# A change to a kernel

A Trainium2 kernel in raw Bass. Each change is traced through the code before it is run; then its result is given, and at the end why.

## The inputs

From the reference program:

~~~python
D_MODEL = 2048
BATCH = 1
SEQ = 256
DEPTH = 1
CHUNK = 64
PLE_DIM = 256
DN_HEADS = 16
DN_HEAD_DIM = 128
DN_WIDTH = DN_HEADS * DN_HEAD_DIM
SHORT_CONV = 4
CONV_CH = D_MODEL
CONV_KERNEL = 31
N_BRANCHES = 2
EPS = 1e-6
IN_SIZES = (3 * DN_WIDTH,
            DN_WIDTH,
            DN_HEADS,
            DN_HEADS,
            2 * CONV_CH,
            CONV_CH,
            N_BRANCHES * D_MODEL)
IN_COLS = sum(IN_SIZES)
N_HEADS = 16
QK_NOPE_DIM = 128
ROPE_DIM = 64
V_HEAD_DIM = 128
Q_LORA_RANK = 512
KV_LORA_RANK = 512
MLA_WIDTH = N_HEADS * V_HEAD_DIM
CONV_WIDTH = D_MODEL
CONV_K = 3
ROPE_THETA = 10000.0
RMS_EPS = 1e-6
BLOCK_Q = 128
IN_SPLIT = [
    Q_LORA_RANK,
    KV_LORA_RANK,
    ROPE_DIM,
    MLA_WIDTH,
    CONV_WIDTH,
    CONV_WIDTH,
    CONV_WIDTH,
    CONV_WIDTH,
    D_MODEL,
    D_MODEL,
]
IN_TOTAL = sum(IN_SPLIT)
_drawn_inputs = setup_inputs
def setup_inputs(seed=0):
    out = dict(first_inputs(seed))
    for name, value in second_inputs(seed + 1).items():
        if name != "x":
            out[name + "_2"] = value
    return out
def setup_inputs(seed=0):
    import zlib
    import numpy as np
    out = dict(_drawn_inputs(seed))
    spreads = {}
    factors = {'b_gate': 8.0,
     'b_dw': 2.892,
     'ln_b': 6.536,
     'pre_norm_g_2': 2.822,
     'q_a_norm_g_2': 8.0,
     'kv_a_norm_g_2': 8.0,
     'post_norm_g_2': 5.432}
    for name, (base, spread) in spreads.items():
        noise = np.random.default_rng([zlib.crc32(name.encode()), seed]).standard_normal(out[name].shape)
        drawn = base * np.exp(spread * noise) if base else spread * noise
        out[name] = __import__('jax').numpy.asarray(drawn.astype(out[name].dtype))
    for name, factor in factors.items():
        out[name] = (out[name] * factor).astype(out[name].dtype)
    return out
~~~

## The kernel

This version passes the check below. Parts that the changes do not touch are left out, as marked.

~~~python
from contextlib import ExitStack
import concourse.bass as bass
from concourse import mybir
ALU = mybir.AluOpType
ACT = mybir.ActivationFunctionType
AX = mybir.AxisListType
F32 = mybir.dt.float32
F32R = mybir.dt.float32r
I32 = mybir.dt.int32
P = 128
TOK = 256
TT = TOK // P
D = 2048
KT = D // P
NB = 512
NJ = D // NB
CT = NB // P
CHUNK_KT = 4
CHUNK = CHUNK_KT * NB
HALF = CHUNK // 2
RAW = 4
HL = 4
LEAD = 3
LO_CREDIT = 2 * RAW
# ... lines 25 to 27 left out
HEADS, DK = 16, 128
SEQ_CHUNK = 64
# ... lines 30 to 35 left out
SHORT = 4
# ... lines 37 to 64 left out
R_DW, R_BDW, R_LNG, R_LNB, R_GPRE, R_GPRE2, R_CW2, R_SC = 0, 31, 32, 33, 34, 35, 36, 40
N_ROWS = R_SC + 3 * SHORT
# ... lines 67 to 77 left out
SMALL_DECAYS, SMALL_MEAN, SMALL_RSTD, SMALL_P = range(1, 5)
ROW_SLOT = P // KT
SLOT_GAINS, SLOT_SC = R_LNG // ROW_SLOT, R_SC // ROW_SLOT
N_GAINS = R_CW2 + 3 - R_LNG
# ... lines 82 to 92 stand in the diff
        self.kn, self.hn, self.bn = len(halves), sum(n for n, _ in halves), blocks
def plan():
    full = (2, HALF)
# ... lines 96 to 121 left out
        for _ in range(iters):
# ... lines 123 to 131 left out
        self.eng, self.sem, self.n = eng, sem, 0
    def inc(self, ins):
        ins.then_inc(self.sem, 1)
        self.n += 1
    def wait(self, lag=0):
# ... lines 137 to 150 left out
def build_layer(nc, t, out):
# ... lines 152 to 154 left out
    def sem(name):
        if name not in sems:
            sems[name] = ctx.enter_context(nc.semaphore(name))
        return sems[name]
    def sb(name, shape, dt=F32, stack=ctx):
        return stack.enter_context(nc.sbuf_tensor(name, shape, dt))
# ... lines 161 to 176 left out
    with ctx:
# ... lines 178 to 185 left out
        ones_mean = sb("ones_mean", [P, P])
        pc = sb("pc", [P, KT, N_ROWS])
        pc2 = sb("pc2", [P, N_ROWS2])
        lnh = sb("lnh", [P, KT, 2])
# ... lines 190 to 204 left out
        w_hi = sb("w_hi", [P, HL, HALF], F32R)
        w_lo = sb("w_lo", [P, HL, HALF], F32R)
# ... lines 207 to 209 left out
        with ExitStack() as st:
# ... lines 211 to 237 left out
            lnsq = s1("lnsq", [P, CT, TOK])
            lnt = s1("lnt", [P, CT, TOK])
            luh, lul = s1("luh", [P, CT, TOK], F32R), s1("lul", [P, CT, TOK], F32R)
            var = s1("var", [P, TT])
            rows = s1("rows", [P, TOK])
# ... lines 243 to 249 stand in the diff
            qtok, qd = s1("qtok", [P, TT, GH, DK]), s1("qd", [P, TT, GH, DK])
            ktok, kb = s1("ktok", [P, TT, GH, DK]), s1("kb", [P, TT, GH, DK])
# ... lines 252 to 314 left out
        acc = ctx.enter_context(nc.psum_tensor("acc", [P, 2, TT, NB], F32))
        X = ctx.enter_context(nc.psum_tensor("aux", [P, 4, NB], F32))
        landed = [sem(f"raw_landed{i}") for i in range(RAW)]
        hi_ready, lo_ready, w_used = sem("hi_ready"), sem("lo_ready"), sem("w_used")
        acc_free = [sem("acc0_free"), sem("acc1_free")]
        def used(ph, hl, i=0):
            return HL + ph.h0 + hl + 1 + i * ph.hn
        def freed(ph, bl, i=0):
            return 2 * ((ph.b0 + bl) // 2) + 2 + i * ph.bn
        block = ctx.enter_context(nc.Block())
        @block.sync
        def _(sp):
            def load(ph, cl, src, i=0, shape=None):
                k = ph.k0 + cl
                if k >= RAW:
                    last = max(h for h, (c, _, _) in enumerate(HALVES) if c == k - RAW)
                    sp.wait_ge(lo_ready, LO_CREDIT + last + 1 + i * ph.hn)
                elif not isinstance(i, int):
                    sp.wait_ge(lo_ready, LO_CREDIT + 2 * (k - RAW) + 1 + i * ph.hn)
# ... lines 334 to 342 left out
            def rows(src):
                return src.rearrange("r (k c) -> (r k) c", c=P)
            def place(r, n):
                slot, at = divmod(r * KT, P)
                return crow[at:at + n * KT, slot]
            for r, name in ((R_GPRE, "g_pre"), (R_LNG, "ln_g"), (R_LNB, "ln_b")):
                sp.dma_start(place(r, 1), rows(t[name])).then_inc(sem("gains_rows_landed"), 16)
            sp.dma_start(place(R_GPRE2, 1), rows(t["pre_norm_g_2"].rearrange("(a n) -> a n", a=1))).then_inc(sem("gains_rows_landed"), 16)
            sp.dma_start(place(R_CW2, TAPS2), rows(t["conv_w_2"])).then_inc(sem("gains_rows_landed"), 16)
# ... lines 352 to 355 left out
            sp.dma_start(place(R_BDW, 1), rows(t["b_dw"])).then_inc(sem("rows_landed"), 16)
# ... lines 357 to 410 left out
        def _(pool):
# ... lines 412 to 471 left out
            def bias(i):
# ... lines 473 to 479 left out
            bias(0)
            c.restart()
            with pool.Fori(0, PH["GLU"].iters) as i:
                gates_out(i)
# ... lines 484 to 493 stand in the diff
            def inverse_norm(i, dst, src, n, post):
                pool.wait_ge(sem("qk_square"), i * 2 + (n + 1))
                c.step()
                c.link(g.tensor_scalar(dcol[:, dst], dcol[:, src], 0.25, EPS, ALU.mult, ALU.add))
                c.link(g.tensor_tensor(dcol[:, dst], dcol[:, dst], neg_half[:, 0:1].to_broadcast([P, TT, GH]), ALU.pow))
# ... lines 499 to 522 left out
            def delta_out(d):
                pool.wait_ge(sem("oT_lo"), 2 * (d + 1))
                for n, tile in ((0, oh), (1, ol)):
                    pool.dma_start(oT_dram[n, bass.ds(d, 1)].rearrange("a p n -> p (a n)"),
                                   tile[:].rearrange("p a b -> p (a b)")).then_inc(sem("oT_out"), 16)
                pool.wait_ge(sem("oT_out"), 32 * (d + 1))
            def reload(src, dst, ph, i, q):
# ... lines 530 to 540 stand in the diff
            c.link(g.memset(uwide[:], 0.0))
            pool.sem_inc(sem("zeros_ready"), 1)
            c.restart()
# ... lines 544 to 632 left out
        def _(act):
            c = Chain(act, sem("act_order"))
            A = nc.scalar.activation
            def split(h, i=0, hn=0, kn=0):
# ... lines 637 to 640 left out
                act.wait_ge(w_used, h + 1 + i * hn)
                nc.scalar.copy(w_hi[:, h % HL, 0:n], raw[:, k % RAW, x * HALF:x * HALF + n]).then_inc(hi_ready, 1)
            def ahead(ph, hl, i=0):
                split(ph.h0 + hl + LEAD, i, ph.hn, ph.kn)
            def sig(ins, name, value):
                ins.then_inc(sem(name), 1)
                act.wait_ge(sem(name), value)
# ... lines 648 to 650 left out
            def x_scaled(q):
                A(xt[:, 0, q * NB:(q + 1) * NB], xt[:, 0, q * NB:(q + 1) * NB], ACT.Copy, scale=stat[:, 2:3]).then_inc(sem("xn0_ready"), 1)
            def stationary_hi(dst, kt, bank, scale_col, tr_sem, tr_value, hi_sem, hi_value):
                act.wait_ge(tr_sem, tr_value)
                c.inc(A(dst[:, kt], X[:, bank, 0:TOK], ACT.Copy, scale=scale_col[0]))
                sig(A(dst[:, kt + 1], X[:, bank, TOK:2 * TOK], ACT.Copy, scale=scale_col[1]), hi_sem, hi_value)
# ... lines 657 to 675 left out
            def decays_exp():
                act.wait_ge(sem("small_done"), SMALL_DECAYS)
# ... lines 678 to 690 left out
            def half_tanh(dst, s, done, name=None, half=lambda n: 0.5):
                act.wait_ge(w_used, done)
                for n in range(TT):
                    ins = A(dst[:, n], acc[:, s, n], ACT.Tanh, scale=half(n))
                    if name is None:
                        ins.then_inc(acc_free[s], 1)
# ... lines 697 to 708 left out
            def gate_tanh(kind, tile, ph, bl, i, value):
                act.wait_ge(acc_free[kind], freed(ph, bl, i))
# ... lines 711 to 732 left out
            with act.Fori(0, ph.iters) as i:
                for hl in range(ph.hn):
                    ahead(ph, hl, i)
                    if hl == 3:
                        act.wait_ge(sem("conv_done"), i + 1)
# ... lines 738 to 742 left out
                    if hl == 24:
                        act.wait_ge(acc_free[1], freed(ph, -1, i))
# ... lines 745 to 747 left out
            for hl in range(ph.hn):
                ahead(ph, hl)
                if hl == 3:
                    act.wait_ge(sem("conv_done"), NJ)
# ... lines 752 to 759 left out
            def z_block(j):
                if j:
                    act.wait_ge(acc_free[1 - j % 2], freed(PH["ZB"], j - 1))
# ... lines 763 to 768 left out
            def z_steps(hl):
                if at_block(hl, 0) is not None:
                    z_block(at_block(hl, 0))
                if at_block(hl, 3) is not None:
                    szT_copy(at_block(hl, 3))
# ... lines 774 to 786 stand in the diff
                        if not first:
                            act.wait_ge(sem(("qT_tr", "kT_tr")[n]), i * 2)
                        c.inc(nc.scalar.copy(dst[:, 0].rearrange("p h d -> p (h d)"), X[:, 2]))
# ... lines 790 to 809 stand in the diff
                            act.wait_ge(sem("tok_tr"), i * 3 + n)
                        sig(A(cth[:].rearrange("p t n -> p (t n)"), cy[:].rearrange("p h n -> p (h n)"), ACT.Tanh, scale=0.5),
# ... lines 812 to 823 left out
            def bank_copies(dst, banks, tr, dv, name, per=2, at=0):
                for x in range(TT):
                    act.wait_ge(sem(tr), dv(per, at + x + 1))
                    sig(nc.scalar.copy(dst[:, x].rearrange("p h d -> p (h d)"), X[:, banks[x]]), name, dv(per, at + x + 1))
            def delta(hl, dv):
# ... lines 829 to 841 left out
                if hl in (18, 20, 22, 24):
                    n = (hl - 18) // 2
                    x, rows = n // 2, slice(n % 2 * SEQ_CHUNK, (n % 2 + 1) * SEQ_CHUNK)
# ... lines 845 to 856 left out
                if hl == 30:
                    act.wait_ge(sem("oT_tr"), dv(1, 1))
                    for q in range(2):
# ... lines 860 to 904 stand in the diff
            c.restart()
            with act.Fori(1, NJ) as i:
# ... lines 907 to 931 left out
            def evac_square(dst, ssq, scratch, ph, bl, i, scale=lambda x: 1.0):
                s = (ph.b0 + bl) % 2
                act.wait_ge(w_used, used(ph, 8 * bl + 7, i))
                for x in range(TT):
                    c.link(A(dst(x), acc[:, s, x], ACT.Copy, scale=scale(x)))
                for x in range(TT):
                    A(scratch(x), dst(x), ACT.Square, accum_out=ssq(x)).then_inc(acc_free[s], 1)
                act.wait_ge(acc_free[s], freed(ph, bl, i))
            act.wait_ge(sem("small_done"), SMALL_P)
# ... lines 941 to 953 left out
            for hl in range(ph.hn):
                ahead(ph, hl)
                if hl % 2:
                    act.wait_ge(w_used, used(ph, hl))
                    for s in range(2):
                        for x in range(TT):
                            nc.scalar.copy(e[:, x, (hl - 1 + s) * NB:(hl + s) * NB], acc[:, s, x]).then_inc(acc_free[s], 1)
            def stationary_block(dst, j, base, scale=lambda kt: 1.0):
                act.wait_ge(sem("op_tr"), base - OP_X1 + j + 1)
                bank0 = 2 * (j % 2)
                for q in range(2):
                    for a in range(2):
                        kt = CT * j + 2 * q + a
# ... lines 967 to 1021 left out
            def heads_evac(dst, bl, i, n=NB):
                act.wait_ge(w_used, used(ph, 2 * bl + 1, i))
                for x in range(TT):
                    nc.scalar.copy(dst(x), acc[:, bl % 2, x, 0:n]).then_inc(acc_free[bl % 2], 1)
# ... lines 1026 to 1029 left out
            with act.Fori(0, ph.iters) as i:
                for hl in range(ph.hn):
# ... lines 1032 to 1051 left out
                    if hl == 16:
                        act.wait_ge(w_used, used(ph, 15, i))
                        for x in range(TT):
                            A(cg[:, x], acc[:, 0, x], ACT.Copy, scale=rstd2(x)).then_inc(acc_free[0], 1)
# ... lines 1056 to 1110 left out
        def _(dve):
# ... lines 1112 to 1114 left out
            def sig(ins, name, value):
                ins.then_inc(sem(name), 1)
                dve.wait_ge(sem(name), value)
# ... lines 1118 to 1128 left out
            def rep(ap, n):
                return ap.unsqueeze(1).to_broadcast([P, n, ap.shape[1]])
# ... lines 1131 to 1135 left out
            def gated(dst, tanh, s, done, free):
                dve.wait_ge(w_used, done)
                for x in range(TT):
                    V.scalar_tensor_tensor(dst(x), tanh(x), 1.0, acc[:, s, x], ALU.add, ALU.mult).then_inc(acc_free[s], 1)
                dve.wait_ge(acc_free[s], free)
            dve.sem_inc(lo_ready, LO_CREDIT)
            c.inc(V.memset(upad[:, :, 0:TAPS - 1], 0.0))
            c.wait()
            dve.sem_inc(sem("conv_done"), 1)
# ... lines 1145 to 1202 left out
            def narrow_copy():
                dve.wait_ge(w_used, used(PH["BA"], 0))
# ... lines 1205 to 1230 left out
            def glu(ph, bl, i, sg_free, value):
                dve.wait_ge(acc_free[0], sg_free)
# ... lines 1233 to 1235 left out
            def gate_bias(kind, ph, bl, i, value):
                dve.wait_ge(sem("bias_landed"), 32 * value)
                dve.wait_ge(w_used, used(ph, 8 * bl + 7, i))
                for x in range(TT):
                    V.tensor_tensor((gtA, gtB)[kind][:, x], acc[:, kind, x], bgt[:, kind, :], ALU.add).then_inc(acc_free[kind], 1)
# ... lines 1241 to 1272 left out
            with dve.Fori(0, ph.iters) as i:
# ... lines 1274 to 1287 left out
                dve.sem_inc(sem("conv_done"), 1)
# ... lines 1289 to 1306 left out
            gate_bias(1, ph, 1, 0, NJ)
            ph = PH["ZB"]
# ... lines 1309 to 1323 stand in the diff
                    z_gate(at_block(hl, 1))
                conv_steps(steps, 16 + hl, 4, 44)
# ... lines 1326 to 1343 stand in the diff
                            c.wait(GH - 1)
                            win, w = cpad[:, h, k:k + TOK], wq4[:, n, h, k:k + 1]
# ... lines 1346 to 1352 left out
                    if hl == silu:
                        dve.wait_ge(sem("cth_ready"), i * 3 + (n + 1))
                        sig(V.scalar_tensor_tensor(flat(cth), flat(cth), 1.0, flat(cy), ALU.add, ALU.mult), "s_ready", i * 3 + (n + 1))
                    if hl == back + 2 and n < 2:
# ... lines 1357 to 1363 stand in the diff
                    dve.sem_inc(sem("kb_ready"), 1)
            def z_silu(ph, i):
                dve.wait_ge(sem("tanh_ready"), i + (TANH_Z + 1))
                gated(lambda x: sz[:, x].rearrange("p h d -> p (h d)"), lambda x: cth[:, x], 1, used(ph, 31, i), freed(ph, 3, i))
            def delta(hl, dv):
# ... lines 1369 to 1415 left out
                for n in range(NCH):
                    x, rows = n // 2, slice(n % 2 * SEQ_CHUNK, (n % 2 + 1) * SEQ_CHUNK)
# ... lines 1418 to 1439 left out
                if hl == 31:
                    for q in range(2):
                        dve.wait_ge(sem("oT_hi"), dv(2, q + 1))
                        sig(V.scalar_tensor_tensor(ol[:, 2 * q:2 * q + 2], X[:, q].rearrange("p (a b) -> p a b", a=2), pc2[:, R2_DN:R2_DN + 1],
                                                   oh[:, 2 * q:2 * q + 2].bitcast(F32), ALU.mult, ALU.subtract), "oT_lo", dv(2, q + 1))
            dve.wait_ge(sem("gate_out"), 32 * NJ)
# ... lines 1446 to 1476 stand in the diff
            c.restart()
            with dve.Fori(1, NJ) as i:
# ... lines 1479 to 1503 left out
            def merged_lo(hi, lo, j, base):
                for q in range(2):
                    dve.wait_ge(sem("m_hi"), 2 * (base + j) + q + 1)
                    kt = slice(CT * j + 2 * q, CT * j + 2 * q + 2)
# ... lines 1508 to 1519 left out
            def mix_gain(j):
                js = slice(j * NB, (j + 1) * NB)
                dve.wait_ge(acc_free[j % 2], freed(PH["MIX"], j))
# ... lines 1523 to 1533 left out
            dve.wait_ge(acc_free[1], freed(ph, NJ - 1))
# ... lines 1535 to 1555 left out
            def ple(j):
                js = slice(j * NB, (j + 1) * NB)
                dve.wait_ge(sem("tanh_ready"), TANH_PLE + j + 1)
                for x in range(TT):
                    V.scalar_tensor_tensor(e[:, x, js], pth[:, x], 1.0, e[:, x, js], ALU.add, ALU.mult).then_inc(acc_free[j % 2], 1)
                dve.wait_ge(acc_free[j % 2], freed(ph, j))
# ... lines 1562 to 1611 left out
            dve.wait_ge(w_used, used(PH["KR"], 0))
# ... lines 1613 to 1640 left out
            with dve.Fori(0, ph.iters) as i:
                for hl in range(ph.hn):
# ... lines 1643 to 1645 left out
                    if hl == 5:
                        dve.wait_ge(acc_free[1], freed(ph, 1, i))
# ... lines 1648 to 1670 left out
                    if hl == 24:
                        dve.wait_ge(acc_free[0], freed(ph, 4, i))
                        dve.wait_ge(w_used, used(ph, 23, i))
                        for x in range(TT):
                            V.scalar_tensor_tensor(cg[:, x], acc[:, 1, x], rstd2(x), cg[:, x], ALU.mult, ALU.mult).then_inc(acc_free[1], 1)
# ... lines 1676 to 1688 left out
                dve.wait_ge(w_used, used(ph, 39, i))
                for x in range(TT):
                    V.scalar_tensor_tensor(zs[:, x], acc[:, 1, x], rstd2_squared(x), zs[:, x], ALU.mult, ALU.mult).then_inc(acc_free[1], 1)
# ... lines 1692 to 1740 left out
            def out_gain(j):
                js = slice(j * NB, (j + 1) * NB)
                dve.wait_ge(acc_free[j % 2], freed(PH["OUT"], j))
# ... lines 1744 to 1753 left out
            dve.wait_ge(acc_free[1], freed(ph, NJ - 1))
# ... lines 1755 to 1763 left out
        def _(pe):
            T = nc.tensor
            r1, r2 = (r1h, r1l), (r2h, r2l)
            def gemm(ph, hl, i, ops, kt0, bl, start, stop, n=NB, off=0, kts=2):
                h, b = ph.h0 + hl, ph.b0 + bl
                s = b % 2
                pe.wait_ge(lo_ready, LO_CREDIT + h + 1 + i * ph.hn)
                if start and b >= 2:
                    pe.wait_ge(acc_free[s], 2 * (b // 2) + i * ph.bn)
                for k in range(kts):
                    at = slice(k * NB + off, k * NB + off + n)
                    for x in range(TT):
                        xs_ = slice(x * P, (x + 1) * P)
                        for m, (a, w) in enumerate(((ops[0], w_hi), (ops[0], w_lo), (ops[1], w_hi))):
                            ins = T.matmul(acc[:, s, x, 0:n], a[:, kt0 + k, xs_], w[:, h % HL, at],
                                           start=start and k == 0 and m == 0, stop=stop and k == kts - 1 and m == 2)
                ins.then_inc(w_used, 1)
# ... lines 1781 to 1786 stand in the diff
                    cols_ = slice(kt * n, (kt + 1) * n)
                    for m, (a, w) in enumerate(((ops[0], w_hi), (ops[0], w_lo), (ops[1], w_hi))):
                        ins = T.matmul(X[0:n, bank, 0:TOK], w[:, ph.h0 % HL, cols_], a[:, kt, :],
                                       start=kt == 0 and m == 0, stop=kt == KT - 1 and m == 2)
                ins.then_inc(w_used, 1)
# ... lines 1792 to 1795 left out
            def channels_first(src, bank):
                for a in range(CT):
                    for x in range(TT):
                        ins = T.transpose(X[:, bank + a // 2, (a % 2) * TOK + x * P:(a % 2) * TOK + (x + 1) * P],
                                          src(x, a), ident[:])
                return ins
            def cols(tile):
                return lambda x, a: tile[:, x, a * P:(a + 1) * P]
            pe.sem_inc(w_used, HL)
# ... lines 1805 to 1807 left out
            T.transpose(X[:, 3, 0:n], crow[0:n, SLOT_GAINS], ident[0:n, 0:n]).then_inc(sem("rows_tr"), 1)
# ... lines 1809 to 1819 left out
            def rows_transposed():
# ... lines 1821 to 1825 left out
                T.transpose(X[:, 1, P:P + n], crow[0:n, SLOT_SC + 1], ident[0:n, 0:n]).then_inc(sem("rows_tr"), 1)
            def log_decays():
                pe.wait_ge(sem("mask_ready"), MASK_TRI)
                pe.wait_ge(sem("prep_ready"), PREP_GLOG)
                for x in range(TT):
                    T.matmul(X[:, 3, 64 + x * HEADS:64 + (x + 1) * HEADS], tri_incl[:], glog[:, x], start=True, stop=True)
                    T.matmul(X[:, 3, 96 + x * HEADS:96 + (x + 1) * HEADS], same[:], glog[:, x], start=True, stop=True)
                    for n in range(2):
                        at = 128 + (2 * x + n) * HEADS
                        ins = T.matmul(X[:, 3, at:at + HEADS], half_ones[:, n, :], glog[:, x], start=True, stop=True)
                ins.then_inc(sem("small_done"), 1)
            def u_transposed(ph, i):
                pe.wait_ge(acc_free[1], freed(ph, -1, i))
                channels_first(cols(u), 0).then_inc(sem("uT_tr"), 1)
# ... lines 1840 to 1870 left out
            def z_transposed(j):
                pe.wait_ge(acc_free[j % 2], freed(PH["ZB"], j))
                channels_first(cols(sz0), 2).then_inc(sem("zT_tr"), 1)
            for hl in range(ph.hn):
# ... lines 1875 to 1893 stand in the diff
                        for x in range(TT):
                            for h in range(GH):
                                ins = T.transpose(X[:, 2 + x, h * DK:(h + 1) * DK], pf[:, h * TOK + x * P:h * TOK + (x + 1) * P], ident[:])
# ... lines 1897 to 1907 left out
            def per_head_tr(bank, src, name=None):
                for x, h in PAIRS:
                    ins = T.transpose(X[:, bank + x, h * P:(h + 1) * P], src[:, x, h], ident[:])
                    if name is not None and h == GH - 1:
                        ins.then_inc(sem(name), 1)
                return ins
            def delta(hl, dv, i=None):
                if hl == 0:
                    pe.wait_ge(sem("kb_ready"), dv(1, 1))
                    per_head_tr(0, ktok, "kT_tr")
                    pe.wait_ge(sem("vb_ready"), dv(1, 1))
                    per_head_tr(2, kb).then_inc(sem("kbT_tr"), 1)
                if hl == 1:
                    pe.wait_ge(sem("kT_ready"), dv(2, 2))
                    pe.wait_ge(sem("gm_ready"), dv(1, 1))
                    T.matmul(X[:, 0], strict_lo[:], gm[:].rearrange("p t h i -> p (t h i)"), start=True, stop=True).then_inc(sem("decay_done"), 1)
# ... lines 1924 to 1938 left out
                for l in range(LEVELS):
# ... lines 1940 to 1945 left out
                        per_chunk(0, rows_of(bf), rows_of(tinv)).then_inc(sem("lx_done"), 1)
                    if hl == 6 + 2 * l:
# ... lines 1948 to 1955 stand in the diff
                    pe.wait_ge(sem("inv_ready"), dv(LEVELS, LEVELS))
                    pe.wait_ge(sem("k_scaled"), dv(1, 1))
                    for x, h in PAIRS:
                        ins = T.matmul(X[:, x, h * P:(h + 1) * P], uwide[:, x, h], vb[:, x, h], start=True, stop=True)
# ... lines 1960 to 1965 left out
                for n in range(NCH):
                    x, rows = n // 2, slice(n % 2 * SEQ_CHUNK, (n % 2 + 1) * SEQ_CHUNK)
# ... lines 1968 to 1973 left out
                    if hl == 17 + 2 * n:
# ... lines 1975 to 1984 left out
                        if n < NCH - 1:
                            for h in range(GH):
                                ins = T.matmul(X[:, 0, hs[h]], ke[rows, x, h], us[rows, x, h], start=True, stop=True)
                            ins.then_inc(sem("scan_done"), 1)
                if hl == 29:
# ... lines 1990 to 2007 stand in the diff
                    ins.then_inc(sem("small_done"), 1)
                own(ph, hl, 0)
# ... lines 2010 to 2016 stand in the diff
                        pe.wait_ge(sem("uw_ready"), dv(4, 4))
                    if hl == 25:
# ... lines 2019 to 2028 left out
            def merged_tr(tile, j, base):
                pe.wait_ge(sem("m_ready"), base + j + 1)
                channels_first(cols(tile), 0).then_inc(sem("m_tr"), 1)
# ... lines 2032 to 2042 left out
            ins.then_inc(sem("small_done"), 1)
# ... lines 2044 to 2052 left out
            for hl in range(ph.hn):
                n, kt = divmod(hl, 2)
                pe.wait_ge(lo_ready, LO_CREDIT + ph.h0 + hl + 1)
                for s in range(2):
                    if kt == 0:
                        pe.wait_ge(acc_free[s], 2 * ((ph.b0 + 2 * n + s) // 2))
# ... lines 2059 to 2062 left out
                ins.then_inc(w_used, 1)
            def operand_tr(tile, base, j):
# ... lines 2065 to 2067 left out
                channels_first(lambda x, a: tile[:, x, j * NB + a * P:j * NB + (a + 1) * P], 2 * (j % 2)).then_inc(sem("op_tr"), 1)
# ... lines 2069 to 2088 left out
            for hl in range(ph.hn):
# ... lines 2090 to 2098 left out
                if hl == 3:
                    pe.wait_ge(sem("op_ready"), OP_LAT - OP_X1 + 1)
                    channels_first(cols(qa_t), 0).then_inc(sem("op_tr"), 1)
            pe.wait_ge(sem("op_ready"), OP_LAT - OP_X1 + 2)
            pe.wait_ge(sem("krT_ready"), 1)
            channels_first(cols(kva_t), 2).then_inc(sem("op_tr"), 1)
# ... lines 2105 to 2107 left out
            with pe.Fori(0, ph.iters) as i:
                for hl in range(ph.hn):
                    if hl < 8:
                        bl, q = divmod(hl, 2)
# ... lines 2112 to 2116 left out
                    if hl == 5:
                        pe.wait_ge(acc_free[0], freed(ph, 0, i))
                        pe.wait_ge(acc_free[1], freed(ph, 1, i))
# ... lines 2120 to 2129 left out
                    if hl == 9:
                        pe.wait_ge(acc_free[0], freed(ph, 2, i))
                        pe.wait_ge(acc_free[1], freed(ph, 3, i))
# ... lines 2133 to 2161 left out
                    if hl == 25:
                        pe.wait_ge(acc_free[1], freed(ph, 5, i))
                        channels_first(cols(cg), 0).then_inc(sem("u2_tr"), 1)
                    if hl == 39:
                        pe.wait_ge(acc_free[1], freed(ph, 7, i))
                        channels_first(cols(zs), 2).then_inc(sem("bz_tr"), 1)
# ... lines 2168 to 2215 left out
~~~

## The check

Each version is built for the chip and then run in the instruction-level simulator with its race detector on. The run must end, and the outputs must be finite and agree with the reference within bounds. A version can fail by a data race, a semaphore race, a deadlock, NaN or inf, wrong values, a read of memory that it has not written, or a refusal by the build. The simulator fills memory that was never written with NaN and refuses most reads of bytes that still belong to an earlier tile.

## Change 1, to the kernel above

~~~diff
--- before.py
+++ after.py
@@ -82,11 +82,8 @@
 SLOTS = SLOT_SC + 2
 AT_ROWS2 = N_ROWS % ROW_SLOT * KT
 R2_QA, R2_KV, R2_DN, N_ROWS2 = 0, 4, 8, 9
-OWN = ((8, 9, 10, (11, 14), 15, 16), (16, 18, 19, (20, 22), 23, 24), (24, 25, 26, (27, 29), 30, 31))
-OWN_BANKS = (2, 2, 0)
-LN_MEAN = 29
-LN_NORM = (6, 7, 8, 9)
-LN_VALUE, LN_SILU, LN_SPLIT = (7, 12, 17, 22), (11, 16, 21, 26), (13, 18, 23, 28)
+OWN = ((8, (10, 13), 14, 16), (16, (18, 21), 22, 23), (24, (25, 28), 29, 30))
+LN_TANH, LN_SILU, LN_HI, LN_LO = (12, 16, 20, 24), (13, 17, 21, 25), (14, 18, 22, 26), (15, 19, 23, 27)
 class Phase:
     def __init__(self, k0, h0, b0, iters, halves, blocks):
         self.k0, self.h0, self.b0, self.iters = k0, h0, b0, iters
@@ -243,7 +240,6 @@
             rdiag = s1("rdiag", [P, TT, P])
         with ExitStack() as st:
             s1 = lambda n, shape, dt=F32: sb(n, shape, dt, st)
-            praw = s1("praw", [P, TT, NB])
             cpad = s1("cpad", [P, GH, SHORT - 1 + TOK])
             cy = s1("cy", [P, GH, TOK])
             cth = s1("cth", [P, TT, NB])
@@ -484,10 +480,36 @@
                 pool.wait_ge(sem("gate_out"), 32 * i + 32)
                 bias(i + 1)
             gates_out(3)
+            q4 = lambda q: y[:, CT * q:CT * (q + 1)]
+            row4 = rows[:].unsqueeze(1).to_broadcast([P, CT, TOK])
+            pool.wait_ge(sem("rows_ready"), 1)
+            pool.wait_ge(sem("conv_done"), NJ + 1)
+            for q in range(NJ):
+                g.tensor_tensor(q4(q), q4(q), row4, ALU.subtract).then_inc(sem("ln_centered"), 1)
             rsqrt(var[:], var[:], 1.0, sem("square_ready"), SQ_LN)
-            def ln_out(q):
+            def ln_value(q):
+                if q:
+                    pool.wait_ge(sem("ln_silu"), q)
+                for a in range(CT):
+                    kt = CT * q + a
+                    ins = g.tensor_scalar(lnsq[:, a], y[:, kt], pc[:, kt, R_LNG:R_LNG + 1], pc[:, kt, R_LNB:R_LNB + 1], ALU.mult, ALU.add)
+                    if a < CT - 1:
+                        c.inc(ins)
+                    else:
+                        ins.then_inc(sem("ln_value"), 1)
+            pool.wait_ge(sem("rows_ready"), 2)
+            pool.wait_ge(sem("ln_centered"), NJ)
+            for q in range(NJ):
+                g.tensor_tensor(q4(q), q4(q), row4, ALU.mult).then_inc(sem("ln_norm"), 1)
+                if q == 0:
+                    pool.wait_ge(sem("ln_norm"), 1)
+                    ln_value(0)
+            pool.wait_ge(sem("ln_norm"), NJ)
+            for q in range(NJ):
                 pool.wait_ge(sem("ln_silu"), q + 1)
                 g.tensor_tensor(lnt[:], lnt[:], szT[:, CT * q:CT * (q + 1)], ALU.mult).then_inc(sem("ln_out"), 1)
+                if q < NJ - 1:
+                    ln_value(q + 1)
                 pool.wait_ge(sem("ln_lo"), q + 1)
                 for n, tile in ((0, luh), (1, lul)):
                     pool.dma_start(uT_dram[n, q], tile[:].rearrange("p a b -> p (a b)")).then_inc(sem("uT_out"), 16)
@@ -530,11 +552,7 @@
                 pool.wait_ge(w_used, used(ph, ph.hn - 7 + 2 * q, i))
                 for n, r in enumerate(dst):
                     pool.dma_start(r[:, CT * q:CT * (q + 1), :].rearrange("p a b -> p (a b)"), src[n, q]).then_inc(sem(f"operand_landed{q}"), 16)
-            ln_out(0)
-            ln_out(1)
             columns_q(0)
-            ln_out(2)
-            ln_out(3)
             columns_k(0, True)
             pool.wait_ge(sem("uT_out"), 32 * NJ)
             c.inc(g.memset(qkT[:], 0.0))
@@ -774,13 +792,10 @@
             for hl in range(ph.hn):
                 ahead(ph, hl)
                 z_steps(hl)
-                if hl == LN_MEAN + 1:
-                    act.wait_ge(sem("small_done"), SMALL_MEAN)
-                    sig(nc.scalar.copy(rows[:], X[:, 0, 0:TOK]), "rows_ready", 1)
             def z_steps_end(hl):
                 z_steps(PH["ZB"].hn + hl)
             def own(ph, hl, i, first):
-                for n, (evac, _, pad, (_, conv_end), silu, back) in enumerate(OWN):
+                for n, (evac, (conv, conv_end), silu, back) in enumerate(OWN):
                     if hl == back + 1 and n < 2:
                         dst = (qtok, ktok)[n]
                         act.wait_ge(sem("tok_tr"), i * 3 + (n + 1))
@@ -790,20 +805,13 @@
                         sig(nc.scalar.copy(dst[:, 1].rearrange("p h d -> p (h d)"), X[:, 3]), "tok_ready", i * 2 + (n + 1))
                         sig(A(cy[:].rearrange("p h n -> p (h n)"), dst[:].rearrange("p t h d -> p (t h d)"), ACT.Square),
                             "qk_sq", i * 2 + (n + 1))
-                for n, (evac, _, pad, (_, conv_end), silu, back) in enumerate(OWN):
+                for n, (evac, (conv, conv_end), silu, back) in enumerate(OWN):
                     if hl == evac:
-                        if n or not first:
-                            act.wait_ge(sem("ch_tr"), i * 3 + n)
                         act.wait_ge(w_used, used(ph, 8 * n + 7, i))
-                        for x in range(TT):
-                            nc.scalar.copy(praw[:, x], acc[:, n % 2, x]).then_inc(acc_free[n % 2], 1)
-                    if hl == pad:
-                        act.wait_ge(sem("ch_tr"), i * 3 + (n + 1))
                         act.wait_ge(sem("conv4_done"), i * 3 + (n + 1))
-                        b = OWN_BANKS[n]
-                        c.inc(nc.scalar.copy(cpad[:, 0:2, SHORT - 1:], X[:, b].rearrange("p (a b) -> p a b", a=2)))
-                        sig(nc.scalar.copy(cpad[:, 2:4, SHORT - 1:], X[:, b + 1].rearrange("p (a b) -> p a b", a=2)),
-                            "cpad_ready", i * 3 + (n + 1))
+                        for q in range(2):
+                            nc.scalar.copy(cpad[:, 2 * q:2 * q + 2, SHORT - 1:],
+                                           acc[:, n % 2, q].rearrange("p (a b) -> p a b", a=2)).then_inc(acc_free[n % 2], 1)
                     if hl == silu:
                         act.wait_ge(sem("conv4_done"), i * 3 + (n + 2))
                         if n or not first:
@@ -860,45 +868,43 @@
                         sig(A(oh[:, 2 * q:2 * q + 2], X[:, q].rearrange("p (a b) -> p a b", a=2), ACT.Copy, scale=pc2[:, R2_DN:R2_DN + 1]),
                             "oT_hi", dv(2, q + 1))
             ph = PH["QKVZ"]
-            def ln_value(q, n):
-                if n == 0:
-                    act.wait_ge(sem("ln_norm"), q + 1)
-                    if q:
-                        act.wait_ge(sem("ln_silu"), q)
-                if n == 2 and q:
+            def ln_values(q):
+                act.wait_ge(sem("ln_norm"), q + 1)
+                if q:
                     act.wait_ge(sem("ln_lo"), q)
-                for a in (2 * n % CT, 2 * n % CT + 1):
+                for a in range(CT):
                     kt = CT * q + a
-                    if n < 2:
-                        ins = A(lnsq[:, a], y[:, kt], ACT.Identity, scale=pc[:, kt, R_LNG:R_LNG + 1], bias=pc[:, kt, R_LNB:R_LNB + 1])
+                    ins = A(lnt[:, a], y[:, kt], ACT.Tanh, scale=lnh[:, kt, 0:1], bias=lnh[:, kt, 1:2])
+                    if a < CT - 1:
+                        c.inc(ins)
                     else:
-                        ins = A(lnt[:, a], y[:, kt], ACT.Tanh, scale=lnh[:, kt, 0:1], bias=lnh[:, kt, 1:2])
-                    ins.then_inc(sem("ln_value"), 1)
-            def ln_square(q, tile):
-                act.wait_ge(sem("ln_centered"), q + 1)
-                if q >= 2:
-                    act.wait_ge(sem("ln_sq_used"), q - 1)
-                sig(A(tile[:].rearrange("p a b -> p (a b)"), y[:, CT * q:CT * (q + 1)].rearrange("p a b -> p (a b)"), ACT.Square), "ln_sq", q + 1)
+                        ins.then_inc(sem("ln_value"), 1)
             for hl in range(ph.hn):
                 ahead(ph, hl)
                 if hl < 4:
                     z_steps_end(hl)
                 own(ph, hl, 0, True)
-                if hl < 2:
-                    ln_square(2 * hl, lnsq)
-                    ln_square(2 * hl + 1, lnt)
-                if hl == 5:
+                if hl == 2:
+                    act.wait_ge(sem("small_done"), SMALL_MEAN)
+                    sig(nc.scalar.copy(rows[:], X[:, 0, 0:TOK]), "rows_ready", 1)
+                if hl == 11:
                     act.wait_ge(sem("small_done"), SMALL_RSTD)
+                    act.wait_ge(sem("ln_centered"), NJ)
                     sig(nc.scalar.copy(rows[:], X[:, 1, 0:TOK]), "rows_ready", 2)
-                if hl in LN_SPLIT:
-                    q = LN_SPLIT.index(hl)
+                if 4 <= hl < 4 + NJ:
+                    q = hl - 4
+                    act.wait_ge(sem("ln_centered"), q + 1)
+                    if q:
+                        act.wait_ge(sem("ln_sq_used"), q)
+                    sig(A(lnsq[:].rearrange("p a b -> p (a b)"), y[:, CT * q:CT * (q + 1)].rearrange("p a b -> p (a b)"), ACT.Square), "ln_sq", q + 1)
+                if hl in LN_TANH:
+                    ln_values(LN_TANH.index(hl))
+                if hl in LN_HI:
+                    q = LN_HI.index(hl)
                     act.wait_ge(sem("ln_out"), q + 1)
                     if q:
                         act.wait_ge(sem("uT_out"), 32 * q)
                     sig(nc.scalar.copy(luh[:].rearrange("p a b -> p (a b)"), lnt[:].rearrange("p a b -> p (a b)")), "ln_hi", q + 1)
-                for q, at in enumerate(LN_VALUE):
-                    if at <= hl < at + 4:
-                        ln_value(q, hl - at)
             values(0)
             z_tanh(ph, 0)
             act.wait_ge(sem("uT_out"), 32 * NJ)
@@ -1309,15 +1315,6 @@
             def z_gate(j):
                 dve.wait_ge(sem("tanh_ready"), TANH_ZB + j + 1)
                 gated(lambda x: sz0[:, x], lambda x: th0[:, x], j % 2, used(PH["ZB"], 8 * j + 7), freed(PH["ZB"], j))
-            q4 = lambda tile, q: tile[:, CT * q:CT * (q + 1)]
-            row4 = rep(rows[:], CT)
-            def ln_centered(q):
-                dve.wait_ge(sem("rows_ready"), 1)
-                V.tensor_tensor(q4(y, q), q4(y, q), row4, ALU.subtract).then_inc(sem("ln_centered"), 1)
-            def ln_norm(q):
-                dve.wait_ge(sem("rows_ready"), 2)
-                dve.wait_ge(sem("ln_centered"), NJ)
-                V.tensor_tensor(q4(y, q), q4(y, q), row4, ALU.mult).then_inc(sem("ln_norm"), 1)
             for hl in range(ph.hn):
                 ahead(ph, hl)
                 if at_block(hl, 1) is not None:
@@ -1326,18 +1323,15 @@
                 if 16 + hl == 44:
                     c.wait()
                     dve.sem_inc(sem("conv_done"), 1)
-                if hl == LN_MEAN + 2:
-                    ln_centered(0)
-                    ln_centered(1)
             c.restart()
             ph = PH["QKVZ"]
             def own(ph, hl, i):
                 if hl == 0:
                     for n in range(3):
                         c.link(V.tensor_copy(wq4[:, n], pc[:, bass.ds(i * GH, GH), R_SC + n:N_ROWS:3]))
-                for n, (_, _, _, (conv, conv_end), silu, back) in enumerate(OWN):
+                for n, (_, (conv, conv_end), silu, back) in enumerate(OWN):
                     if hl == conv:
-                        dve.wait_ge(sem("cpad_ready"), i * 3 + (n + 1))
+                        dve.wait_ge(acc_free[n % 2], freed(ph, n, i))
                     if conv <= hl <= conv_end:
                         steps, m = [(k, h) for k in range(SHORT) for h in range(GH)], conv_end - conv + 1
                         for k, h in steps[16 * (hl - conv) // m:16 * (hl - conv + 1) // m]:
@@ -1357,7 +1351,7 @@
                         dve.wait_ge(sem("qk_sq"), i * 2 + (n + 1))
                         sig(V.tensor_reduce(col(8 + n), cy[:].rearrange("p a n -> p (a n)").rearrange("p (m d) -> p m d", d=DK), AX.X, ALU.add),
                             "qk_square", i * 2 + (n + 1))
-                if hl == 31:
+                if hl == 30:
                     dve.wait_ge(sem("cols_ready"), i + 1)
                     c.link(V.tensor_tensor(th(ktok), th(ktok), over(col(2), DK), ALU.mult))
                     c.link(V.tensor_tensor(th(kb), th(ktok), over(col(3), DK), ALU.mult))
@@ -1446,31 +1440,27 @@
             dve.wait_ge(sem("mask_ready"), MASK_LVL)
             c.link(V.memset(cpad[:, :, 0:SHORT - 1], 0.0))
             dve.sem_inc(sem("conv4_done"), 1)
+            q4 = lambda tile, q: tile[:, CT * q:CT * (q + 1)]
             for hl in range(ph.hn):
                 ahead(ph, hl)
-                if hl == 0:
-                    ln_centered(2)
-                    ln_centered(3)
                 if hl == 1:
                     z_gate(NJ - 1)
                 own(ph, hl, 0)
-                if hl == 2:
+                if hl == 8:
                     dve.wait_ge(sem("ln_sq_used"), NJ)
                     sig(V.tensor_copy(var[:], X[:, 0:TT, 0]), "square_ready", SQ_LN)
-                if hl == 4:
+                if hl == 9:
                     dve.wait_ge(sem("rstd_ready"), RSTD_LN)
                     for x in range(TT):
                         c.inc(V.tensor_scalar(rdiag[:, x], ident[:], var[:, x:x + 1], float(D), ALU.mult, ALU.mult))
                     c.wait()
                     dve.sem_inc(sem("rdiag_ready"), 1)
-                if hl in LN_NORM:
-                    ln_norm(LN_NORM.index(hl))
                 if hl in LN_SILU:
                     q = LN_SILU.index(hl)
-                    dve.wait_ge(sem("ln_value"), 2 * CT * (q + 1))
+                    dve.wait_ge(sem("ln_value"), 2 * (q + 1))
                     sig(V.scalar_tensor_tensor(lnt[:], lnt[:], 1.0, lnsq[:], ALU.add, ALU.mult), "ln_silu", q + 1)
-                if hl in LN_SPLIT:
-                    q = LN_SPLIT.index(hl)
+                if hl in LN_LO:
+                    q = LN_LO.index(hl)
                     dve.wait_ge(sem("ln_hi"), q + 1)
                     sig(V.tensor_tensor(lul[:], lnt[:], luh[:].bitcast(F32), ALU.subtract), "ln_lo", q + 1)
             z_silu(ph, 0)
@@ -1781,6 +1771,25 @@
             def model_half(ph, hl, i, ops, hl0=0, bl0=0):
                 bl, q = divmod(hl - hl0, 8)
                 gemm(ph, hl, i, ops, 2 * q, bl0 + bl, q == 0, q == 7)
+            def channel_half(ph, hl, i, ops):
+                bl, q = divmod(hl, 8)
+                h, b = ph.h0 + hl, ph.b0 + bl
+                s = b % 2
+                pe.wait_ge(lo_ready, LO_CREDIT + h + 1 + i * ph.hn)
+                if q == 0:
+                    pe.wait_ge(acc_free[s], 2 * (b // 2) + i * ph.bn)
+                for k in range(2):
+                    for a in range(CT):
+                        at = slice(k * NB + a * P, k * NB + (a + 1) * P)
+                        for m, (r, w) in enumerate(((ops[0], w_hi), (ops[1], w_hi), (ops[0], w_lo))):
+                            ins = T.matmul(acc[:, s, a // 2, a % 2 * TOK:(a % 2 + 1) * TOK], w[:, h % HL, at], r[:, 2 * q + k],
+                                           start=q == 0 and k == 0 and m == 0 and a % 2 == 0, stop=q == 7 and k == 1 and m == 2 and a % 2 == 1)
+                ins.then_inc(w_used, 1)
+            def heads_half(ph, hl, i, ops):
+                if hl < 8 * 3:
+                    channel_half(ph, hl, i, ops)
+                else:
+                    model_half(ph, hl, i, ops)
             def narrow(ph, ops, n, bank):
                 pe.wait_ge(lo_ready, LO_CREDIT + ph.h0 + 1)
                 for kt in range(KT):
@@ -1875,19 +1884,9 @@
                 model_half(ph, hl, 0, r1)
                 if at_block(hl, 2) is not None:
                     z_transposed(at_block(hl, 2))
-                if hl == LN_MEAN:
-                    pe.wait_ge(sem("conv_done"), NJ + 1)
-                    for kt in range(KT):
-                        ins = T.matmul(X[:, 0, 0:TOK], ones_mean[:], y[:, kt], start=kt == 0, stop=kt == KT - 1)
-                    ins.then_inc(sem("small_done"), 1)
             ph = PH["QKVZ"]
             def own(ph, hl, i):
-                for n, (_, to_channels, _, _, _, back) in enumerate(OWN):
-                    if hl == to_channels:
-                        pe.wait_ge(acc_free[n % 2], freed(ph, n, i))
-                        if n == 1:
-                            pe.wait_ge(sem("tok_ready"), i * 2 + 1)
-                        channels_first(cols(praw), OWN_BANKS[n]).then_inc(sem("ch_tr"), 1)
+                for n, (_, _, _, back) in enumerate(OWN):
                     if hl == back:
                         pe.wait_ge(sem("s_ready"), i * 3 + (n + 1))
                         pf = cth[:].rearrange("p a b -> p (a b)")
@@ -1948,8 +1947,6 @@
                         pe.wait_ge(sem("xs_ready"), dv(LEVELS, l + 1))
                         ins = per_chunk(0, rows_of(xs), rows_of(uinv))
                         if l < LEVELS - 1:
-                            if hl == 10 and i is not None:
-                                pe.wait_ge(sem("cpad_ready"), i * 3 + 1)
                             ins = per_chunk(2, rows_of(uinv), rows_of(xs))
                         ins.then_inc(sem("ly_done"), 1)
                 if hl == 15:
@@ -1990,18 +1987,23 @@
                     pe.wait_ge(sem("o_gated"), dv(1, 1))
                     channels_first(lambda x, a: otok[:, x, a], 0).then_inc(sem("oT_tr"), 1)
             for hl in range(ph.hn):
-                model_half(ph, hl, 0, r1)
+                heads_half(ph, hl, 0, r1)
                 if hl == 2:
                     z_transposed(NJ - 1)
-                if hl < 2:
-                    for q, tile in ((2 * hl, lnsq), (2 * hl + 1, lnt)):
-                        pe.wait_ge(sem("ln_sq"), q + 1)
-                        for x in range(TT):
-                            for a in range(CT):
-                                ins = T.matmul(X[:, x, 0:1], tile[:, a, x * P:(x + 1) * P], ones_mean[:, 0:1],
-                                               start=q == 0 and a == 0, stop=q == NJ - 1 and a == CT - 1)
-                        ins.then_inc(sem("ln_sq_used"), 1)
-                if hl == 4:
+                if hl == 1:
+                    pe.wait_ge(sem("conv_done"), NJ + 1)
+                    for kt in range(KT):
+                        ins = T.matmul(X[:, 0, 0:TOK], ones_mean[:], y[:, kt], start=kt == 0, stop=kt == KT - 1)
+                    ins.then_inc(sem("small_done"), 1)
+                if 4 <= hl < 4 + NJ:
+                    q = hl - 4
+                    pe.wait_ge(sem("ln_sq"), q + 1)
+                    for x in range(TT):
+                        for a in range(CT):
+                            ins = T.matmul(X[:, x, 0:1], lnsq[:, a, x * P:(x + 1) * P], ones_mean[:, 0:1],
+                                           start=q == 0 and a == 0, stop=q == NJ - 1 and a == CT - 1)
+                    ins.then_inc(sem("ln_sq_used"), 1)
+                if hl == 10:
                     pe.wait_ge(sem("rdiag_ready"), 1)
                     for x in range(TT):
                         ins = T.matmul(X[:, 1, x * P:(x + 1) * P], ones_mean[:], rdiag[:, x], start=True, stop=True)
@@ -2010,7 +2012,7 @@
             for i in range(1, NJ):
                 dv = lambda per, n: (i - 1) * per + n
                 for hl in range(ph.hn):
-                    model_half(ph, hl, i, r1)
+                    heads_half(ph, hl, i, r1)
                     if hl == 9:
                         pe.wait_ge(sem("inv_ready"), dv(LEVELS, 2))
                     if hl == 16:
~~~

### Trace

1. Hunks in order.
   - `OWN` shrinks to (evac, (conv, conv_end), silu, back), and the LN schedules become `LN_TANH`, `LN_SILU`, `LN_HI`, `LN_LO`.
   - `praw` (4 KiB per partition) leaves the second stack.
   - Pool takes over centering, normalising and the affine `ln_value`, and `columns_q(0)` now follows all of LN.
   - ACT loses the mean copy in ZB. It evacuates `acc` straight into `cpad` and does tanh, squares (`lnsq` only) and the `rows` copies.
   - DVE drops centering and norm, waits on `acc_free` for the conv, and scales k at hl 30.
   - PE gains `channel_half` for hl < 24 and loses `ch_tr`; the mean moves to QKVZ hl 1, squares to hl 4..7, rstd to hl 10.

2. `channel_half` layout. Stationary is `w[:, h % HL, at]`, 128x128; moving is `r[:, 2*q+k]`, 128x256. Output partitions are the channels of group a, at `acc[:, s, a // 2, a % 2 * TOK...]`. For a = 0..3 that is bank 0 cols 0-255, bank 0 cols 256-511, bank 1 cols 0-255, bank 1 cols 256-511. ACT reads `acc[:, n % 2, q]` split `(a b)` with a=2 into `cpad[:, 2q:2q+2, 3:]`, so head 2q+a matches. The three products are hi·hi, lo·hi and hi·lo, as in `gemm`. Float32r weights as stationary already appear in `narrow`.

3. Do two groups in one bank destroy each other? At q=0, k=0, a=0, m=0, start is set and clears the bits of the whole bank. a=0 then finishes m=1 and 2. a=1, m=0 has no start, finds clear bits and overwrites, and later matmuls add. The Trainium skill's PSUM page gives exactly this idiom (first_mm only on the first matmul in the bank, disjoint columns). a=2 starts the other bank. No second start falls inside the block, so this closes.

4. `acc_free` counts. Two evacuation copies per block give two increments, and `freed(ph, n, i)` is 2*((b0+n)//2)+2+i*bn. PE waits 2*(b//2)+i*bn at q=0, as in `gemm`. Block 2 (hl 16) needs the evacuation of block 0, done at ACT hl 8; block 3 (hl 24) needs that of block 1, at ACT hl 16. DVE at hl 10 waits for the value of block 0; the next increments of that semaphore need PE block 2. The two sets cannot mix.

5. `cpad` reuse. Evac n waits `conv4_done >= 3i+n+1`. The initial `sem_inc` gives 1 and each conv adds one, so i=0, n=1 needs 2 (conv 0, ending hl 13), and i=1, n=0 needs 4 (three convs). DVE's `acc_free` wait covers both copies. Conv start and ACT evac hl are 10/8, 18/16, 25/24, so there is no cycle.

6. `cy`: does conv 1 at hl 18 overwrite the square before it is reduced? ACT squares into `cy` at hl 17. DVE reduces at `hl == back + 2` = 18 inside n=0 and waits by `sig`; only then does the same loop reach n=1's conv. For n=1, back+2 = 25 equals conv 2's start and the order is the same. ACT at hl 24 runs the square loop ahead of the evac loop. Closed.

7. Banks 2 and 3 without the `tok_ready` wait. PE's second `back` (hl 23) waits `s_ready` 3i+2. That needs `cth_ready` from ACT hl 22, after ACT passed `tok_ready` at hl 17. Third `back` (hl 30) needs `s_ready` 3i+3 through ACT hl 29, after the copy of hl 24. The removed `cpad_ready` wait at hl 10 protected the removed transposes in bank 2. The kept wait at hl 16, `uw_ready` dv(4,4), stands ahead of the first `back`. Some scan lines are left out; the old code already wrote banks 2/3 at hl 16, 18 and 24.

8. Mean and variance. PE hl 1 waits `conv_done` NJ+1, which DVE posts in ZB at hl 28. ACT hl 2 copies X bank 0 to `rows`. Pool subtracts after `rows_ready` 1, which also orders it after PE's read of `y`. ACT hl 4+q waits `ln_centered` q+1 and `ln_sq_used` q; PE hl 4+q waits `ln_sq` q+1. Is bank 0 written while ACT still reads it? ACT waits for its own copy before the first square, so no. DVE hl 8 reads X after `ln_sq_used` 4; Pool computes rsqrt; DVE hl 9 builds `rdiag`; PE hl 10 writes bank 1; ACT hl 11 copies it after `ln_centered` 4, so the old `rows` is no longer read. No cycle.

9. Pool multiply. It waits `rows_ready` 2 and `ln_centered` 4. ACT's squares of `y` precede `rows_ready` 2. `ln_value(0)` follows a wait on `ln_norm` 1, and later `ln_value(q+1)` follows `ln_norm` 4. PE's last reads of `lnsq` precede `rdiag_ready`, hence `rows_ready` 2.

10. `ln_value` has two producers; could two increments from one satisfy `2*(q+1)`? For q=0, Pool's second increment needs `ln_silu` 1, and ACT's second sits behind `ln_silu` 1 and `ln_lo` 1. Both follow DVE's wait for 2. For q=3 the wait of 8 meets exactly 4+4. Only the last of four instructions signals. ScalarE is strict FIFO per the skill. For Pool, the GPSIMD page has each core finish its share of N before N+1, with completion joining all cores, so the last op covers the first three. Closed.

11. LN buffers over q=1. ACT hl 16 writes `lnt` after `ln_lo` 1. DVE hl 17 makes silu. Pool multiplies by `szT` and posts `ln_out` 2, then writes `lnsq` for q=2 after `ln_silu` 2. ACT hl 18 writes `luh` after `uT_out` 32; DVE hl 19 writes `lul` after `ln_hi` 2. The last is q=3 at hl 24, 25, 26, 27. In-place and legal; Pool touches SBUF only, and its `pc` columns are pointer scalars.

12. `columns_q(0)` is now behind `ln_lo` 4 (DVE hl 27). DVE's visible need is `cols_ready` 1 at hl 30, and `qk_square` 2 comes at hl 25. No circular wait. In later iterations DVE waits `cols_ready` i+1 at hl 30, while `delta_out` needs `oT_lo` from hl 31. Whether Pool runs `columns_k` ahead of `delta_out` is left out, so this stays open.

13. Memory. The first stack closes after `rdiag` and the second opens at the same level, so second-stack tiles may lie over first-stack ones. Without `praw`, the later tiles printed here, `cpad` to `kb`, shift down 4 KiB, and `cpad` is now at the base, with its memset ahead of hl 0. The first-stack tiles at that base are in lines left out. No printed line shows a live overlap. This is an unresolved risk.

14. Weighing: flags, counts, banks and LN handshakes all close. The riskiest new access is the unstarted odd half of each `acc` bank, closed by `a % 2 == 0` in the start flag. Remaining doubts are the shifted overlay (a race if it fails) and Pool's hidden order. The forecast is a pass.

Verdict before the run: it passes the check (chance of passing: 69 in 100).

### Result

The version failed with a data race.

~~~text
PsumBankConflict: PSUM bank conflict (core 0): PE WRITE(aux) and the earlier Activation READ(aux) both use PSUM bank 4, partitions 0-31, and nothing orders them: the earlier instruction is Activation instruction #404 and engine PE is only synchronized with Activation instructions through #403.
Prior Instruction I-2610 : ACT Activation wait:S[oT_tr]>=R[Activation_Activation___fori_2317_i_snap_2320] out=[dt.float32r@oh_set:[[1024, 128], [1, 512]]] in=[dt.float32@aux_set:[[2048, 128], [1, 512]], 0, dt.float32@pc2_set+8:[[9, 128], [1, 1]], 0] func=ActivationFunctionType.Copy  update:S[oT_hi]++1
Current Instruction I-10858 :  PE Matmult wait:S[kb_ready]>=2 out=[dt.float32@aux_set:[[2048, 128], [1, 128]]] in=[dt.float32@ident_set:[[128, 128], [1, 128]], dt.float32@ktok_set:[[1024, 128], [1, 128]]] start_tensor_calc=True stop_tensor_calc=True is_transpose=True tile_size=(128, 128) tile_position=(0, 0) 
~~~

## Trying a fix

The current instruction, I-10858, is `per_head_tr(0, ktok, "kT_tr")`: with `kb_ready` >= 2 it opens `delta` of i = 2 and writes aux bank 0, PSUM bank 4. The prior one, ACT #404, is the `oh` copy of `X[:, q]` at hl 30 of i = 1. `kb_ready` is PE's only printed wait there that could cover it. The change moved k scaling from `if hl == 31:` to hl 30, so DVE posts `kb_ready` before its hl 31 wait for `oT_hi`; synchronization ends at #403. DVE's own `ol` reads of the two banks lose their cover likewise. A repair can put `kb_ready` behind both readers. Restoring hl 31 does so, likely because the left-out loop calls `delta` before `own`; an `oT_hi` wait on PE alone would miss the DVE reads.

~~~diff
--- before.py
+++ after.py
@@ -1352,5 +1352,5 @@
                         sig(V.tensor_reduce(col(8 + n), cy[:].rearrange("p a n -> p (a n)").rearrange("p (m d) -> p m d", d=DK), AX.X, ALU.add),
                             "qk_square", i * 2 + (n + 1))
-                if hl == 30:
+                if hl == 31:
                     dve.wait_ge(sem("cols_ready"), i + 1)
                     c.link(V.tensor_tensor(th(ktok), th(ktok), over(col(2), DK), ALU.mult))
~~~

At hl 31 the scaling again follows the DVE waits that the kernel before the change relied on, so `kb_ready` covers the ACT and DVE reads of aux banks 0 and 1. No count or space total moves, and PE needs `kb_ready` only in the next `delta`, so no cycle appears. The failing run had reached i = 2, past all LayerNorm work. Left are a hidden fault in the left-out scan lines or late phases, and wrong values; these weigh less. Chance of passing: 80 in 100.

The patched version failed with a data race.

~~~text
RaceCondition: Single-core race (core 0)
WRITE(gy) without proper synchronization with prior op READ(qtok) which is DVE instruction #1316, but this WRITE is only synchronized with DVE instructions through #1314.
Prior Instruction I-6063 : DVE TensorScalarPtr wait:S[w_used]>=317 out=[dt.float32@gy_set+1024:[[4096, 128], [1, 512]]] in=[dt.float32@qtok_set:[[1024, 128], [1, 512]], 1, dt.float32@acc_set:[[2048, 128], [1, 512]]] op0=AluOpType.add reverse0=False op1=AluOpType.mult reverse1=False apply_transpose=False is_tensor_scalar_addr=False is_scalar_tensor_tensor=True is_tensor_tensor_scan=False negate_second_output=False  update:S[acc0_free]++1
[cut]
~~~

### A second try, on top of the first

The bank conflict is gone; a fault it hid shows, the overlay of step 13. DVE #1316 reads `qtok` and writes `gy` at element 1024; a later write to `gy`, cut from the message, also hits `qtok`. The `gy` row is 4096 floats, 16384 bytes, likely at the base where the second stack also starts. Before the change `praw` (4096), `cpad` (4144), `cy` (4096) and `cth` (4096) put `qtok` at 16432 or slightly more with padding, past `gy`. Without `praw` it starts near 12336. The next token tile's write, likely element 3072, covers bytes 12288 to 16384 at most, and so `qtok`. A repair can keep 4 KiB below `qtok`. Allocating `praw` again, unused, restores every second-stack offset at once; a wait would not save `qtok` data from being overwritten.

~~~diff
--- before.py
+++ after.py
@@ -241,4 +241,5 @@
         with ExitStack() as st:
             s1 = lambda n, shape, dt=F32: sb(n, shape, dt, st)
+            praw = s1("praw", [P, TT, NB])
             cpad = s1("cpad", [P, GH, SHORT - 1 + TOK])
             cy = s1("cy", [P, GH, TOK])
~~~

The allocation list becomes that of the kernel before the change, so the space total fits and `qtok` and all later tiles lie clear of `gy` again. The channel evacuation still goes straight to `cpad`, and no count changes. The new risk is that `rdiag` and `rows` now live longer in QKVZ, and a left-out second-stack tile could lie over them at the restored offsets. Phases after the `gy` write and the final values are also unproved; both risks look small. Chance of passing: 85 in 100.

The patched version passed the check.

The check passes; the patched version was not run on a chip. The patch cures both faults and gives up key scaling at hl 30 and the 4 KiB that the change freed. A PE wait on `oT_lo` could keep hl 30.

That `delta` precedes `own`, and where `gy` starts, are guesses. "a wait would not save `qtok` data" is unsupported. If `gy` starts at that base, a write of 512 floats from element 3072 covers bytes 12288 to 14336. The part of `qtok` in those bytes belongs to its first half, which DVE #1316 reads, and the second half lies above them.

## Why change 1 failed

The rule that decides the first fault, from the message and the Trainium skill's PSUM page, is that two engines on one bank and quadrant must be ordered.

Before the change the likely protection was DVE's weight step of hl 31. It needs ACT's `hi_ready` copy of hl 31, which is queued behind the `oh` copies. DVE's `ahead` is not printed. That step would cover ACT's reads alone: DVE's own `ol` reads need `delta` ahead of `own` at hl 31, in the left-out loop.

The second fault's rule, from the message, is that a write to SBUF bytes which two tiles share must be synchronized with the earlier reads of those bytes: DVE #1316 reads `qtok`, and the later write to `gy` is only synchronized with DVE instructions through #1314.

A run on trn2 could go wrong as well: the PSUM page gives `PSUM_COLLISION` and wrong read data if the accesses meet.

The trace in hindsight. No step visited banks 0 and 1 across the boundary between groups. Step 1 recorded "scales k at hl 30", but nothing followed `kb_ready` to its consumer. Step 12 used hl 30 only to look for a cycle through `cols_ready`. Step 7 asked about reuse for "Banks 2 and 3" alone, and step 14 then said that "flags, counts, banks and LN handshakes all close". That was false for the banks: the `kb_ready` handshake had never been checked, and it was missing from the remaining doubts behind the forecast of a pass.

Step 13's doubt about the shifted overlay was justified. The run with only hl 31 restored failed on `gy` and `qtok`, and the patched version, which allocates the 4 KiB again, passed. The step looked down at first-stack tiles; the clash came from a tile of a later phase, in lines left out.

To carry over. When a semaphore increment moves to an earlier step of a software pipeline, list every buffer its waiter overwrites. Check that the last accesses on each engine still precede the increment, or that another wait ahead of the overwrite covers them. Include accesses that are ordered only through an unrelated handshake such as the weight stream. When a tile is removed, check every tile that shifts against what earlier and later phases place on its new bytes.
